# A change to a kernel

A Trainium2 kernel in raw Bass for eight cores. Each change is traced through the code before it is run; then its result is given, and at the end why.

## The inputs

From the reference program:

~~~python
D_MODEL = 2048
BATCH = 16
SEQ = 2048
DEPTH = 1
HEAD_DIM = 128
ATTN_PATTERNS = ((128, 1), (512, 4), (2048, 16))
N_GROUPS = len(ATTN_PATTERNS)
HEADS_PER_GROUP = 4
ATTN_QKV = N_GROUPS * HEADS_PER_GROUP * HEAD_DIM
ATTN_OUT = HEADS_PER_GROUP * HEAD_DIM
BLK = 128
CONV_WIDTH = 1024
CONV_K = 3
MEM_LEN = 256
MEM_HEADS = 4
MEM_HEAD_DIM = 256
MEM_W = MEM_HEADS * MEM_HEAD_DIM
N_BRANCH = 3
EPS = 1e-6
SPLIT_SIZES = (ATTN_QKV, ATTN_QKV, ATTN_QKV, ATTN_OUT,
               CONV_WIDTH, CONV_WIDTH, CONV_WIDTH, CONV_WIDTH,
               MEM_W, MEM_W, N_BRANCH * D_MODEL)
IN_COLS = int(sum(SPLIT_SIZES))
SPLIT_IDX = [int(i) for i in np.cumsum(SPLIT_SIZES)[:-1]]
kernel_name = "hybrid_dilated_attn_shortconv_memory_gated_merge"
def setup_inputs(seed: int = 0) -> dict:
    key = jax.random.key(seed)
    ks = jax.random.split(key, 16)
    f32 = jnp.float32
    def w(k, shape, fan_in):
        return jax.random.normal(k, shape, f32) * (fan_in ** -0.5)
    def gain(k, shape):
        return 1.0 + 0.02 * jax.random.normal(k, shape, f32)
    return {
        "x": jax.random.normal(ks[0], (BATCH, SEQ, D_MODEL), f32),
        "mem": jax.random.normal(ks[1], (BATCH, MEM_LEN, D_MODEL), f32),
        "norm_g": gain(ks[2], (D_MODEL,)),
        "mem_norm_g": gain(ks[3], (D_MODEL,)),
        "w_in": w(ks[4], (D_MODEL, IN_COLS), D_MODEL),
        "attn_q_norm": gain(ks[5], (N_GROUPS, HEAD_DIM)),
        "attn_k_norm": gain(ks[6], (N_GROUPS, HEAD_DIM)),
        "conv_w": w(ks[7], (CONV_K, CONV_WIDTH), CONV_K),
        "mem_w_kv": w(ks[8], (D_MODEL, 2 * MEM_W), D_MODEL),
        "mem_q_norm": gain(ks[9], (MEM_HEAD_DIM,)),
        "mem_k_norm": gain(ks[10], (MEM_HEAD_DIM,)),
        "w_br_attn": w(ks[11], (ATTN_OUT, D_MODEL), ATTN_OUT),
        "w_br_conv": w(ks[12], (CONV_WIDTH, D_MODEL), CONV_WIDTH),
        "w_br_mem": w(ks[13], (MEM_W, D_MODEL), MEM_W),
        "w_out": w(ks[14], (D_MODEL, D_MODEL), D_MODEL),
    }
~~~

## The kernel

This version passes the check below. Parts that the changes do not touch are left out, as marked.

~~~python
import contextlib
import numpy as np
import ml_dtypes
import concourse.bass as bass
import concourse.mybir as mybir
from concourse.bass_utils import run_bass_kernel_spmd
F32 = mybir.dt.float32
BF16 = mybir.dt.bfloat16
AF = mybir.ActivationFunctionType
ALU = mybir.AluOpType
S = 2048
D = 2048
NKC = 16
INC = 17408
EPS = 1e-6
NW = 6
DEPTH = NW - 1
C_Q, C_K, C_V, C_ZA = 0, 1536, 3072, 4608
C_CB, C_CC, C_CV, C_CZ = 5120, 6144, 7168, 8192
C_MQ, C_MZ, C_G = 9216, 10240, 11264
DIL = (1, 4, 16)
# ... lines 22 to 38 left out
        self.dry = dry
# ... lines 40 to 126 left out
def build(nseq=2, debug=False):
    nc = bass.Bass("TRN2", target_bir_lowering=False)
    def din(name, shape, dt=F32):
        return nc.dram_tensor(name, list(shape), dt, kind="ExternalInput").ap()
# ... lines 131 to 137 left out
    conv_w = din("conv_w", [3, 1024])
    mem_w_kv = din("mem_w_kv", [D, 2048])
    mem_q_norm = din("mem_q_norm", [256])
    mem_k_norm = din("mem_k_norm", [256])
    w_br_attn = din("w_br_attn", [512, D])
    w_br_conv = din("w_br_conv", [1024, D])
    w_br_mem = din("w_br_mem", [1024, D])
    w_out = din("w_out", [D, D])
# ... lines 146 to 151 stand in the diff
        dbg = nc.dram_tensor("dbg", [128, 36 * 2048], BF16, kind="ExternalOutput").ap()
    def dscr(name, nblk, nk):
        return nc.dram_tensor(name, [nblk, 128, nk, 128], BF16, kind="Internal").ap()
    ws = {
        "in": dscr("ws_in", 136, 16),
        "kv": dscr("ws_kv", 16, 16),
# ... lines 158 to 173 left out
    with es:
        def sb(name, shape, dt):
            return es.enter_context(nc.sbuf_tensor(name, list(shape), dt))
        hT = sb("hT", [128, 16, 2048], BF16)
        bo = sb("bo", [128, 20, 2048], BF16)
        Db = sb("Db", [128, 4, 2048], BF16)
        wp = sb("wp", [128, NW, 2048], BF16)
        tmp = sb("tmp", [128, 7, 512], F32)
        ub = sb("ub", [128, 2, 514], F32)
        ident = sb("ident", [128, 128], BF16)
# ... lines 184 to 189 stand in the diff
        gmq = sb("gmq", [128, 2], F32)
        gmk = sb("gmk", [128, 2], F32)
        cw = sb("cw", [128, 3, 8], F32)
        sml = sb("sml", [128, 16], F32)
        psb = [es.enter_context(nc.psum_tensor("ps%d" % i, [128, 512], F32)) for i in range(8)]
        def sem(name):
            return es.enter_context(nc.semaphore(name))
        eng_sems = {e: [sem("s_%s_%d" % (e, i)) for i in range(6)] for e in ("pe", "act", "dve", "pool")}
        eng_sems["sp"] = []
        ch_w = _Chan([sem("c_w%d" % i) for i in range(NW)])
# ... lines 200 to 205 left out
        def emit_all(P, plan):
            ps_idle = list(range(8))
            def ps_alloc():
                assert ps_idle, "all psum banks live"
                return ps_idle.pop(0)
            def ps_free(i):
                assert i not in ps_idle
                ps_idle.append(i)
            def PSB(i):
                return ("ps", i)
            def T(i):
                return tmp[:, i, :]
            def TB(i):
                return tmp[:, i, :].bitcast(BF16)
            def TK(i):
                return ("tmp", i)
            def BO(j, c=None):
                return ("bo", j) if c is None else ("bo", j, c)
            def mm(out, lhsT, rhs, start, stop, reads, writes):
                P.op("pe", lambda e: e.matmul(out, lhsT, rhs, start=start, stop=stop, skip_group_check=True),
                     reads, writes)
# ... lines 227 to 235 left out
            def tt(eng, out, in0, in1, op, reads, writes):
                P.op(eng, lambda e: e.tensor_tensor(out=out, in0=in0, in1=in1, op=op), reads, writes)
            def stt(out, in0, scalar, in1, op0, op1, reads, writes):
                P.op("dve", lambda e: e.scalar_tensor_tensor(out=out, in0=in0, scalar=scalar, in1=in1,
                                                             op0=op0, op1=op1), reads, writes)
            def ts(eng, out, in0, scalar1, op0, reads, writes):
                P.op(eng, lambda e: e.tensor_scalar(out=out, in0=in0, scalar1=scalar1, scalar2=None, op0=op0),
                     reads, writes)
            def cp(eng, out, in_, reads, writes):
                if eng == "act":
                    P.op("act", lambda e: e.activation(out=out, in_=in_, func=AF.Copy), reads, writes)
                else:
                    P.op(eng, lambda e: e.tensor_copy(out=out, in_=in_), reads, writes)
# ... lines 249 to 255 stand in the diff
            def w_issue(n):
                desc = plan[n]
                slot = n % NW
                off = 0
                for (name, j) in desc:
                    nk = wnk[name]
                    dst = wp[:, slot, off * 128:(off + nk) * 128]
# ... lines 263 to 266 left out
            def w_prefetch(limit):
                w_convert_upto(limit + CONV_AHEAD - NW)
                while wst["issued"] < min(len(plan), limit):
                    w_issue(wst["issued"])
                    wst["issued"] += 1
            def wget_group(descs, hold=0):
# ... lines 273 to 290 left out
            def wget(*desc):
                return wget_group([desc])[0]
            conv_done = set()
            def convert(name, j, gate):
# ... lines 295 to 297 left out
                dst = ws[name][j]
                src = wsrc[name][j // 4, j % 4] if name == "out" else wsrc[name][j]
                P.dma("pool", lambda e: e.dma_start(out=dst, in_=src), ch_cv, reads=gate, writes=[("ws", name, j)])
            def cdma(dst, src, key):
                P.dma("sp", lambda e: e.dma_start(out=dst, in_=src, allow_slow_non_contiguous=True), ch_c, writes=[key])
            def constants():
                with nc.allow_non_contiguous_dma(reason="tiny const loads"):
                    cdma(gq[:], attn_q_norm.rearrange("g e -> e g"), "gq")
# ... lines 306 to 311 stand in the diff
            if not P.dry:
                cdma(ident[:], c_ident, "ident")
                P.op("dve", lambda e: e.memset(ones[:], 1.0), writes=["ones"])
            def norm_transpose(tiles, xslots, eng, first):
                nx = len(xslots)
                xs = [bo[:, k:k + 2, :].rearrange("p a b -> p (a b)").bitcast(F32) for k in xslots]
                xk = [[BO(k), BO(k + 1)] for k in xslots]
                if first:
# ... lines 320 to 329 left out
                def gain(i):
# ... lines 331 to 345 left out
                def turned(i):
                    s = i % 2
                    dstT, col, dst_keys = tiles[i][2:5]
# ... lines 349 to 378 left out
            def HT(*cs):
                return [("hT", half, c) for half in range(2) for c in cs]
            def proj_fm(wv, wk, c):
                b_ = ps_alloc()
                for kc in range(NKC):
                    mm(psb[b_][:], wv[:, kc, :], hT[:, kc, c * 512:(c + 1) * 512], kc == 0, kc == NKC - 1,
                       [wk] + HT(c), [PSB(b_)])
                return b_
            def rms_a(banks, t_sq):
                sqv = TB(t_sq)
                for i, b_ in enumerate(banks):
                    act(sqv[:, i * 512:(i + 1) * 512], psb[b_][:], AF.Square, [], [PSB(b_), TK(t_sq)])
            def rms_b1(banks, t_sq):
                sqv = TB(t_sq)
                n = len(banks)
                sb_ = ps_alloc()
                for i in range(n):
# ... lines 396 to 407 stand in the diff
            def flush_pending():
                todo = pend[:]
                del pend[:]
# ... lines 411 to 417 stand in the diff
                rr["n"] += 1
                t_sq, t_r = (0, 1) if k == 0 else (5, 4)
# ... lines 420 to 426 stand in the diff
                act(T(t), psb[zb][:], AF.Exp, [], [PSB(zb), TK(t)], scale=-1.0)
                act(T(t), T(t), AF.Ln, [], [TK(t)], bias=1.0)
                act(T(t), T(t), AF.Exp, [], [TK(t)], scale=-1.0)
            ykeys = []
            MK = [("mT", k) for k in range(4)]
            MV = [("mT", k) for k in range(4, 8)]
            def memrows(si):
# ... lines 434 to 437 left out
            def norms(si, xslots, eng):
                mhT, MH = memrows(si)
                tiles = [(x[si, i * 128:(i + 1) * 128, :], norm_g, hT, i * 128, [[("hT", 0, i // 4)], [("hT", 1, i // 4)]])
                         for i in range(16)]
                tiles += [(mem[si, i * 128:(i + 1) * 128, :], mem_norm_g, mhT, i * 128, [MH, MH]) for i in range(2)]
                return norm_transpose(tiles, xslots, eng, si == 0)
            for si in range(nseq):
# ... lines 445 to 447 left out
                def mem_keys(mh):
                    banks = []
                    for e in range(2):
                        wv, wk = wget(("kv", mh * 2 + e))
                        b_ = ps_alloc()
# ... lines 453 to 457 left out
                    if not P.dry:
# ... lines 459 to 462 left out
                        sb_ = ps_alloc()
# ... lines 464 to 495 left out
                def convw(j):
                    return wget_group([[("in", (cb_ + j * 128) // 128)] for cb_ in (C_CZ, C_CB, C_CC, C_CV)])
                def conv_block(j, wts):
                    (wZ, kZ), (wB, kB), (wC, kC), (wV, kV) = wts
                    for c in range(4):
# ... lines 501 to 518 left out
                        tt("dve", u[:, 2:514], psb[bV][:], u[:, 2:514], ALU.mult, [], [PSB(bV), uk])
                        ps_free(bV)
                        if c < 3:
                            cp("pool", un[:, 0:2], u[:, 512:514], [uk], [unk])
                        ts("pool", T(2), u[:, 2:514], cw[:, 0, j:j + 1], ALU.mult, [uk, "cw"], [TK(2)])
                        stt(T(2), u[:, 1:513], cw[:, 1, j:j + 1], T(2), ALU.mult, ALU.add, [uk, "cw"], [TK(2)])
                        stt(T(2), u[:, 0:512], cw[:, 2, j:j + 1], T(2), ALU.mult, ALU.add, [uk, "cw"], [TK(2)])
# ... lines 526 to 734 stand in the diff
                MP = [[("mT", 12), ("mT", 13)], [("mT", 14), ("mT", 15)]]
                def mem_q(u):
                    qb = []
                    for e in range(2):
                        qb.append(proj_fm(u["wq"][e][0], u["wq"][e][1], u["c"]))
                        act(sqt[:, e * 512:(e + 1) * 512], psb[qb[e]][:], AF.Square, [], [PSB(qb[e])] + MSQ)
                    u["qb"] = qb
                def mem_rms(u):
                    sb_ = ps_alloc()
                    for e in range(2):
                        mm(psb[sb_][:], ones[:], sqt[:, e * 512:(e + 1) * 512], e == 0, e == 1, ["ones"] + MSQ,
                           [PSB(sb_)])
                    rms_b2(u["qb"], sb_, [gmq[:, 0:1], gmq[:, 1:2]], [mqt[:, 0:512], mqt[:, 512:1024]],
                           [MMQ, MMQ], 256, 0)
                def mem_scores(u):
                    mh = u["mh"]
# ... lines 751 to 756 left out
                    for mt in range(2):
                        act(pT[:, mt * 512:(mt + 1) * 512], psb[stb[mt]][:], AF.Exp, [], [PSB(stb[mt])] + pk,
                            scale=256 ** -0.5)
                        ps_free(stb[mt])
                def mem_values(u):
                    mh = u["mh"]
                    pk, pT = MP[u["n"] % 2], pts[u["n"] % 2]
                    mob = [ps_alloc(), ps_alloc()]
                    dnb = ps_alloc()
                    for mt in range(2):
                        mm(psb[dnb][:], ones[:], pT[:, mt * 512:(mt + 1) * 512], mt == 0, mt == 1, ["ones"] + pk,
                           [PSB(dnb)])
                    for e in range(2):
                        for mt in range(2):
                            mm(psb[mob[e]][:], mv[:, mt, mh * 256 + e * 128:mh * 256 + (e + 1) * 128],
                               pT[:, mt * 512:(mt + 1) * 512], mt == 0, mt == 1, MV + pk, [PSB(mob[e])])
# ... lines 773 to 817 stand in the diff
                    P.dma("sp", lambda e: e.dma_start(out=dbg[:, 0:16 * 2048], in_=hT[:].rearrange("p a b -> p (a b)")),
                          ch_st, reads=HT(0, 1, 2, 3), writes=["dbg0"])
                    P.dma("sp", lambda e: e.dma_start(out=dbg[:, 16 * 2048:36 * 2048],
                                                      in_=bo[:].rearrange("p a b -> p (a b)")),
                          ch_st, reads=[BO(j) for j in range(20)], writes=["dbg1"])
                mT = Db[:].rearrange("p a b -> p (a b)").rearrange("p (k t) -> p k t", t=512)
# ... lines 824 to 921 left out
        plan = emit_all(Prog(dry=True), None)
        P = Prog(dry=False)
        emit_all(P, plan)
        P.analyze(eng_sems)
        with nc.Block() as block:
            @block.tensor
            def _(e):
                P.emit("pe", e)
            @block.scalar
            def _(e):
                P.emit("act", e)
            @block.vector
            def _(e):
                P.emit("dve", e)
            @block.gpsimd
            def _(e):
                P.emit("pool", e)
            @block.sync
            def _(e):
                P.emit("sp", e)
    return nc
def _consts():
    bf = ml_dtypes.bfloat16
    k = np.arange(128)[:, None]
    q = np.arange(128)[None, :]
# ... lines 947 to 956 stand in the diff
           "mem_q_norm", "mem_k_norm", "w_br_attn", "w_br_conv", "w_br_mem", "w_out")
def kernel(**inputs):
    ncores = 8
    x = np.ascontiguousarray(np.asarray(inputs["x"], dtype=np.float32))
    mem = np.ascontiguousarray(np.asarray(inputs["mem"], dtype=np.float32))
    B = x.shape[0]
    nseq = B // ncores
# ... lines 964 to 974 left out
~~~

## The check

Each version is built for the chip and then run in the instruction-level simulator with its race detector on. The run must end, and the outputs must be finite and agree with the reference within bounds. A version can fail by a data race, a semaphore race, a deadlock, NaN or inf, wrong values, a read of memory that it has not written, or a refusal by the build. The simulator fills memory that was never written with NaN and refuses most reads of bytes that still belong to an earlier tile.

## Change 1, to the kernel above

~~~diff
--- before.py
+++ after.py
@@ -146,6 +146,7 @@
     c_ident = din("c_ident", [128, 128], BF16)
     c_m01 = din("c_m01", [128, 512], BF16)
     c_m2 = din("c_m2", [128, 512], BF16)
+    c_m0 = din("c_m0", [128, 512], BF16)
     y = nc.dram_tensor("y", [nseq, S, D], F32, kind="ExternalOutput").ap()
     dbg = None
     if debug:
@@ -184,6 +185,7 @@
         ones = sb("ones", [128, 128], BF16)
         m01 = sb("m01", [128, 512], BF16)
         m2 = sb("m2", [128, 512], BF16)
+        m0 = sb("m0", [128, 512], BF16)
         pc = sb("pc", [128, 1024], BF16)
         gq = sb("gq", [128, 3], F32)
         gk = sb("gk", [128, 3], F32)
@@ -249,7 +251,8 @@
             wst = {"req": [], "issued": 0, "consumed": 0, "conv": 0, "cap": NW, "gate": []}
             CONV_AHEAD = 32
             def w_convert_upto(n):
-                while wst["conv"] < min(len(plan), n, wst["cap"]):
+                paced = wst["cap"] + 3 * max(0, wst["consumed"] - NW) // 2
+                while wst["conv"] < min(len(plan), n, paced):
                     for (name, j) in plan[wst["conv"]]:
                         convert(name, j, wst["gate"])
                     wst["conv"] += 1
@@ -306,6 +309,7 @@
                     cdma(gk[:], attn_k_norm.rearrange("g e -> e g"), "gk")
                     cdma(m01[:], c_m01, "m01")
                     cdma(m2[:], c_m2, "m2")
+                    cdma(m0[:], c_m0, "m0")
                     cdma(cw[:], conv_w.rearrange("j (c p) -> p j c", p=128), "cw")
                     cdma(gmq[:], mem_q_norm.rearrange("(e p) -> p e", p=128), "gmq")
                     cdma(gmk[:], mem_k_norm.rearrange("(e p) -> p e", p=128), "gmk")
@@ -396,12 +400,13 @@
                     mm(psb[sb_][:], ones[:], sqv[:, i * 512:(i + 1) * 512], i == 0, i == n - 1,
                        ["ones", TK(t_sq)], [PSB(sb_)])
                 return sb_
-            def rms_b2(banks, sb_, gains, outs, out_keys, ndim, t_r):
+            def rms_b2(banks, sb_, gains, outs, out_keys, ndim, t_r, view=None):
+                view = view or (lambda a: a)
                 act(T(t_r), psb[sb_][:], AF.Ln, [], [PSB(sb_), TK(t_r)], scale=1.0 / ndim, bias=EPS)
                 ps_free(sb_)
                 act(T(t_r), T(t_r), AF.Exp, [], [TK(t_r)], scale=-0.5)
                 for i, b_ in enumerate(banks):
-                    stt(outs[i], psb[b_][:], gains[i], T(t_r), ALU.mult, ALU.mult,
+                    stt(outs[i], view(psb[b_][:]), gains[i], view(T(t_r)), ALU.mult, ALU.mult,
                         [TK(t_r)] + gains_keys, [PSB(b_)] + out_keys[i])
                     ps_free(b_)
             pend = []
@@ -411,7 +416,8 @@
                 for f in todo:
                     f()
             rr = {"n": 0}
-            def qk_chunk(wv, wk, c, gain, out, out_key):
+            def qk_chunk(wv, wk, c, gain, dst, out_key):
+                out, view = dst
                 b_ = proj_fm(wv, wk, c)
                 flush_pending()
                 k = rr["n"] % 2
@@ -420,7 +426,7 @@
                 rms_a([b_], t_sq)
                 def fin():
                     sb_ = rms_b1([b_], t_sq)
-                    rms_b2([b_], sb_, [gain], [out], [out_key], 128, t_r)
+                    rms_b2([b_], sb_, [gain], [out], [out_key], 128, t_r, view)
                 pend.append(fin)
             gains_keys = ["gq", "gk", "gmq", "gmk"]
             def silu_exp(zb, t):
@@ -526,209 +532,6 @@
                         tt("pool", bo[:, 4 + j, c * 512:(c + 1) * 512], T(2), T(3), ALU.mult, [TK(2), TK(3)],
                            [BO(4 + j)])
                         yield
-                MEMSTEPS = (((mem_keys, 0), (mem_keys, 1)), ((mem_keys, 2), (mem_keys, 3), (mem_vals, 0)),
-                            ((mem_vals, 1),))
-                for h in range(4):
-                    if si == 0 and h:
-                        for f_, k_ in MEMSTEPS[h - 1]:
-                            f_(k_)
-                    qT = [bo[:, 12 + g, :] for g in range(3)]
-                    kT = [bo[:, 15 + g, :] for g in range(3)]
-                    Vt = [v_.rearrange("p (j e) -> p j e", e=128) for v_ in (bo[:, 18, :], bo[:, 19, :], Db[:, 2, :])]
-                    VK = [[BO(18)], [BO(19)], [("mT", k_) for k_ in range(8, 12)]]
-                    szc = Db[:, 3, :]
-                    ZK = [("mT", k_) for k_ in range(12, 16)]
-                    if si == 0 and h == 0:
-                        wqk = wget_group([[("in", (cb_ + g * 512) // 128)] for g in range(3) for cb_ in (C_Q, C_K)],
-                                         hold=NW)
-                        if not P.dry:
-                            nrm = norms(0, (0, 2, 4, 6), "sp")
-                            next(nrm)
-                            constants()
-                            for i in range(4):
-                                next(nrm)
-                                next(nrm)
-                                w_prefetch(i + 1)
-                            next(nrm)
-                            for c in range(4):
-                                wst["gate"] = [("hT", 1, c)]
-                                wst["cap"] = NW + 2 * c if c < 3 else len(plan)
-                                w_convert_upto(CONV_AHEAD)
-                                for i, (wv, wk) in enumerate(wqk):
-                                    g, which = i // 2, i % 2
-                                    qk_chunk(wv, wk, c, (gq, gk)[which][:, g:g + 1],
-                                             (qT, kT)[which][g][:, c * 512:(c + 1) * 512],
-                                             [BO((12, 15)[which] + g)])
-                                    if c == 0:
-                                        w_prefetch(min(NW, i + 5))
-                                    if c == 3:
-                                        w_prefetch(NW + i + 1)
-                                    if 0 < i < 5:
-                                        next(nrm, None)
-                                    if i < 4:
-                                        next(nrm, None)
-                    for g in range(3):
-                        for which, cbase, dst, gn, gkey in ((0, C_Q, qT[g], gq, "gq"), (1, C_K, kT[g], gk, "gk")):
-                            if si == 0 and h == 0:
-                                continue
-                            wv, wk = wget(("in", (cbase + g * 512 + h * 128) // 128))
-                            if P.dry:
-                                continue
-                            for c in range(4):
-                                qk_chunk(wv, wk, c, gn[:, g:g + 1], dst[:, c * 512:(c + 1) * 512],
-                                         [BO((12 if which == 0 else 15) + g)])
-                        wv, wk = wget(("in", (C_V + g * 512 + h * 128) // 128))
-                        if P.dry:
-                            continue
-                        d = DIL[g]
-                        nbg_ = 16 // d
-                        for jg in range(4):
-                            b_ = ps_alloc()
-                            for jj in range(4):
-                                j = jg * 4 + jj
-                                r, blk = j // nbg_, j % nbg_
-                                st = blk * 128 * d + r
-                                for kc in range(NKC):
-                                    mm(psb[b_][:, jj * 128:(jj + 1) * 128], hT[:, kc, st:st + 127 * d + 1:d],
-                                       wv[:, kc, :], jj == 0 and kc == 0, jj == 3 and kc == NKC - 1,
-                                       [wk] + HT(*((jg,) if d == 1 else (jj,) if d == 4 else range(4))), [PSB(b_)])
-                            flush_pending()
-                            cp("act" if jg % 2 == 0 else "dve", Vt[g][:, jg * 4:(jg + 1) * 4, :],
-                               psb[b_][:].rearrange("p (j e) -> p j e", e=128), [], [PSB(b_)] + VK[g])
-                            ps_free(b_)
-                    wv, wk = wget(("in", (C_ZA + h * 128) // 128))
-                    if P.dry:
-                        convw(2 * h)
-                        convw(2 * h + 1)
-                        continue
-                    for c in range(4):
-                        b_ = proj_fm(wv, wk, c)
-                        flush_pending()
-                        silu_exp(b_, 2 + c % 2)
-                        tt("dve", szc[:, c * 512:(c + 1) * 512], psb[b_][:], T(2 + c % 2), ALU.mult, [TK(2 + c % 2)],
-                           [PSB(b_)] + ZK)
-                        ps_free(b_)
-                    P2 = [TB(6)[:, 0:1024], pc[:]]
-                    P2K = [TK(6), "pc"]
-                    def fronts2():
-                        out = []
-                        for i in range(4):
-                            sc = [(j * 128, 128, kT[2][:, r:2048:16], qT[2][:, r:2048:16])
-                                  for j, r in enumerate(range(4 * i, 4 * i + 4))]
-                            out.append((sc, P2[i // 2][:, (i % 2) * 512:(i % 2) * 512 + 512], P2K[i // 2], m2[:], "m2", 2))
-                        return out
-                    def back2(c):
-                        vals, sums = [], []
-                        for half in range(2):
-                            pv3 = P2[half].rearrange("p (r q) -> p r q", q=128)[:, :, c * 32:(c + 1) * 32]
-                            for j in range(8):
-                                r = half * 8 + j
-                                vals.append(([(r, 512, 16)], Vt[2][:, r, :], pv3[:, j, :], P2K[half]))
-                            sums.append(((half * 8, 8), pv3, P2K[half]))
-                        return vals, sums, 2
-                    def job0(c, p_, pv_, key):
-                        b0 = 4 * c + 2 * p_
-                        K = lambda b: kT[0][:, b * 128:(b + 1) * 128]
-                        Q = lambda b, n: qT[0][:, b * 128:(b + n) * 128]
-                        sc, vals = [], []
-                        o0 = 2 * p_ * 128
-                        if b0 >= 1:
-                            sc.append((0, 128, K(b0 - 1), Q(b0, 1)))
-                            vals.append(([(o0, o0 + 128, 1)], Vt[0][:, b0 - 1, :], pv_[:, 0:128], key))
-                        sc.append((128, 256, K(b0), Q(b0, 2)))
-                        sc.append((384, 128, K(b0 + 1), Q(b0 + 1, 1)))
-                        vals.append(([(o0, o0 + 256, 1)], Vt[0][:, b0, :], pv_[:, 128:384], key))
-                        vals.append(([(o0 + 128, o0 + 256, 1)], Vt[0][:, b0 + 1, :], pv_[:, 384:512], key))
-                        p4 = pv_.rearrange("p (a b q) -> p a b q", a=2, b=2)
-                        sums = [(slice(o0, o0 + 256), p4[:, :, 1, :], key)]
-                        if b0 >= 1:
-                            sums.append((slice(o0, o0 + 256), p4[:, :, 0, :], key))
-                        else:
-                            sums.append((slice(o0 + 128, o0 + 256), p4[:, 1, 0, :], key))
-                        return sc, (vals, sums, 0)
-                    def job1(c, p_, pv_, key):
-                        sc, vals = [], []
-                        for qi in range(2):
-                            r = 2 * p_ + qi
-                            qa = qT[1][:, c * 512 + r:(c + 1) * 512:4]
-                            for w_, kb in ((0, c - 1), (1, c)):
-                                if kb < 0:
-                                    continue
-                                col = (2 * qi + w_) * 128
-                                sc.append((col, 128, kT[1][:, kb * 512 + r:(kb + 1) * 512:4], qa))
-                                vals.append(([(r, 512, 4)], Vt[1][:, r * 4 + kb, :], pv_[:, col:col + 128], key))
-                        p4 = pv_.rearrange("p (a b q) -> p a b q", a=2, b=2)
-                        sums = [((2 * p_, 2), p4[:, :, w_, :], key) for w_ in ((0, 1) if c else (1,))]
-                        return sc, (vals, sums, 1)
-                    fronts, backs = [], []
-                    for f_ in fronts2():
-                        fronts.append(f_)
-                        backs.append(None)
-                    for c in range(4):
-                        for kind in range(4):
-                            slot_ = (0, 5, 1)[len(fronts) % 3]
-                            pv_ = TB(slot_)[:, 0:512]
-                            sc, bk = (job0 if kind < 2 else job1)(c, kind % 2, pv_, TK(slot_))
-                            fronts.append((sc, pv_, TK(slot_), m01[:], "m01", 0 if kind < 2 else 1))
-                            if kind == 3:
-                                backs.append((c, [bk, back2(c)], False, True))
-                            else:
-                                backs.append((c, [bk], kind == 0, False))
-                    cstate = {}
-                    def job_front(idx):
-                        sc, pv_, key, mask, mkey, g_ = fronts[idx]
-                        sb_ = ps_alloc()
-                        for ti, (o_, n_, ka, qa) in enumerate(sc):
-                            mm(psb[sb_][:, o_:o_ + n_], ka, qa, ti == 0, ti == len(sc) - 1,
-                               [BO(12 + g_), BO(15 + g_)], [PSB(sb_)])
-                        act(pv_, psb[sb_][:], AF.Exp, [], [PSB(sb_), key], scale=128 ** -0.5)
-                        ps_free(sb_)
-                        tt("dve", pv_, pv_, mask, ALU.mult, [mkey], [key])
-                    def job_back(idx):
-                        if backs[idx] is None:
-                            return
-                        c, parts, opens, closes = backs[idx]
-                        if opens:
-                            cstate[c] = (ps_alloc(), ps_alloc())
-                        numb, denb = cstate[c]
-                        for pi, (vals, sums, g_) in enumerate(parts):
-                            first, last = opens and pi == 0, closes and pi == len(parts) - 1
-                            for i, ((sl,), va, rhs, key) in enumerate(vals):
-                                mm(psb[numb][:, slice(*sl)], va, rhs, first and i == 0, last and i == len(vals) - 1,
-                                   [key] + VK[g_], [PSB(numb)])
-                            for i, (oc, rhs, key) in enumerate(sums):
-                                if isinstance(oc, tuple):
-                                    o_ = psb[denb][:].rearrange("p (q r) -> p r q", r=16 if g_ == 2 else 4)
-                                    o_ = o_[:, oc[0]:oc[0] + oc[1], :]
-                                elif oc.stop - oc.start == 256:
-                                    o_ = psb[denb][:, oc].rearrange("p (a q) -> p a q", a=2)
-                                else:
-                                    o_ = psb[denb][:, oc]
-                                mm(o_, ones[:], rhs, first and i == 0, last and i == len(sums) - 1,
-                                   [key, "ones"], [PSB(denb)])
-                        if closes:
-                            act(T(4), psb[denb][:], AF.Ln, [], [PSB(denb), TK(4)])
-                            ps_free(denb)
-                            act(T(4), T(4), AF.Exp, [], [TK(4)], scale=-1.0)
-                            tt("dve", T(4), T(4), szc[:, c * 512:(c + 1) * 512], ALU.mult, ZK, [TK(4)])
-                            tt("dve", bo[:, h, c * 512:(c + 1) * 512], psb[numb][:], T(4), ALU.mult, [TK(4)],
-                               [PSB(numb), BO(h)])
-                            ps_free(numb)
-                    flush_pending()
-                    NJ = len(fronts)
-                    def attention():
-                        for idx in range(NJ + 2):
-                            if idx < NJ:
-                                job_front(idx)
-                            if idx >= 2:
-                                job_back(idx - 2)
-                            yield
-                    steps = attention()
-                    for j in (2 * h, 2 * h + 1):
-                        for _ in conv_block(j, convw(j)):
-                            next(steps, None)
-                    for _ in steps:
-                        pass
                 sqt, mqt = Db[:, 2, 0:1024], Db[:, 2, 1024:2048]
                 pts = [Db[:, 3, 0:1024], Db[:, 3, 1024:2048]]
                 MSQ, MMQ = [("mT", 8), ("mT", 9)], [("mT", 10), ("mT", 11)]
@@ -773,45 +576,279 @@
                     act(T(1), psb[dnb][:], AF.Ln, [], [PSB(dnb), TK(1)])
                     ps_free(dnb)
                     u["mob"] = mob
+                def mem_z(u):
+                    u["zb"] = []
+                    for e in range(2):
+                        zb = proj_fm(u["wz"][e][0], u["wz"][e][1], u["c"])
+                        u["zb"].append(zb)
+                        act(T(2 + e), psb[zb][:], AF.Exp, [], [PSB(zb), TK(2 + e)], scale=-1.0)
+                        act(T(2 + e), T(2 + e), AF.Ln, [], [TK(2 + e)], bias=1.0)
                 def mem_gate(u):
                     mh, c = u["mh"], u["c"]
                     cs = slice(c * 512, (c + 1) * 512)
-                    zbs = []
                     for e in range(2):
-                        zb = proj_fm(u["wz"][e][0], u["wz"][e][1], c)
-                        zbs.append(zb)
                         t = 2 + e
-                        act(T(t), psb[zb][:], AF.Exp, [], [PSB(zb), TK(t)], scale=-1.0)
-                        act(T(t), T(t), AF.Ln, [], [TK(t)], bias=1.0)
                         tt("dve", T(t), T(t), T(1), ALU.add, [TK(1)], [TK(t)])
+                        act(T(t), T(t), AF.Exp, [], [TK(t)], scale=-1.0)
                     for e in range(2):
-                        t, zb, mb = 2 + e, zbs[e], u["mob"][e]
-                        act(T(t), T(t), AF.Exp, [], [TK(t)], scale=-1.0)
+                        t, zb, mb = 2 + e, u["zb"][e], u["mob"][e]
                         tt("dve", T(t), psb[zb][:], T(t), ALU.mult, [], [PSB(zb), TK(t)])
                         ps_free(zb)
                         tt("dve", bo[:, 12 + mh * 2 + e, cs], psb[mb][:], T(t), ALU.mult, [TK(t)],
                            [PSB(mb), BO(12 + mh * 2 + e)])
                         ps_free(mb)
-                prev = None
-                nun = 0
+                def mem_wq(mh, hold):
+                    return wget_group([[("in", (C_MQ + mh * 256 + e * 128) // 128)] for e in range(2)], hold=hold)
+                MEMSTEPS = (((mem_keys, 0), (mem_keys, 1)), ((mem_keys, 2), (mem_keys, 3), (mem_vals, 0)),
+                            ((mem_vals, 1),))
+                def qk_dst(g, which, row, c):
+                    if g == 0:
+                        if which:
+                            return row[:, c * 512:(c + 1) * 512], None
+                        v = row[:, c * 512:(c + 1) * 512].rearrange("p (b r i) -> p b i r", b=4, r=4)
+                        return v, lambda a: a.rearrange("p (b i r) -> p b i r", b=4, r=4)
+                    d = DIL[g]
+                    v = row.rearrange("p (r i) -> p i r", r=d)[:, c * 512 // d:(c + 1) * 512 // d, :]
+                    return v, lambda a: a.rearrange("p (i r) -> p i r", r=d)
+                for h in range(4):
+                    if si == 0 and h:
+                        for f_, k_ in MEMSTEPS[h - 1]:
+                            f_(k_)
+                    qT = [bo[:, 12 + g, :] for g in range(3)]
+                    kT = [bo[:, 15 + g, :] for g in range(3)]
+                    Vt = [v_.rearrange("p (j e) -> p j e", e=128) for v_ in (bo[:, 18, :], bo[:, 19, :], Db[:, 2, :])]
+                    VK = [[BO(18)], [BO(19)], [("mT", k_) for k_ in range(8, 12)]]
+                    szc = Db[:, 3, :]
+                    ZK = [("mT", k_) for k_ in range(12, 16)]
+                    if si == 0 and h == 0:
+                        wqk = wget_group([[("in", (cb_ + g * 512) // 128)] for g in range(3) for cb_ in (C_Q, C_K)],
+                                         hold=NW)
+                        if not P.dry:
+                            nrm = norms(0, (0, 2, 4, 6), "sp")
+                            next(nrm)
+                            constants()
+                            for i in range(4):
+                                next(nrm)
+                                next(nrm)
+                                w_prefetch(i + 1)
+                            next(nrm)
+                            for c in range(4):
+                                wst["gate"] = [("hT", 1, c)]
+                                wst["cap"] = NW + 1 + 3 * c
+                                w_convert_upto(CONV_AHEAD)
+                                for i, (wv, wk) in enumerate(wqk):
+                                    g, which = i // 2, i % 2
+                                    qk_chunk(wv, wk, c, (gq, gk)[which][:, g:g + 1],
+                                             qk_dst(g, which, (qT, kT)[which][g], c),
+                                             [BO((12, 15)[which] + g)])
+                                    if c == 0:
+                                        w_prefetch(min(NW, i + 5))
+                                    if c == 3:
+                                        w_prefetch(NW + i + 1)
+                                    if 0 < i < 5:
+                                        next(nrm, None)
+                                    if i < 4:
+                                        next(nrm, None)
+                    for g in range(3):
+                        for which, cbase, dst, gn, gkey in ((0, C_Q, qT[g], gq, "gq"), (1, C_K, kT[g], gk, "gk")):
+                            if si == 0 and h == 0:
+                                continue
+                            wv, wk = wget(("in", (cbase + g * 512 + h * 128) // 128))
+                            if P.dry:
+                                continue
+                            for c in range(4):
+                                qk_chunk(wv, wk, c, gn[:, g:g + 1], qk_dst(g, which, dst, c),
+                                         [BO((12 if which == 0 else 15) + g)])
+                        wv, wk = wget(("in", (C_V + g * 512 + h * 128) // 128))
+                        if P.dry:
+                            continue
+                        d = DIL[g]
+                        nbg_ = 16 // d
+                        for jg in range(4):
+                            b_ = ps_alloc()
+                            for jj in range(4):
+                                j = jg * 4 + jj
+                                r, blk = j // nbg_, j % nbg_
+                                st = blk * 128 * d + r
+                                for kc in range(NKC):
+                                    mm(psb[b_][:, jj * 128:(jj + 1) * 128], hT[:, kc, st:st + 127 * d + 1:d],
+                                       wv[:, kc, :], jj == 0 and kc == 0, jj == 3 and kc == NKC - 1,
+                                       [wk] + HT(*((jg,) if d == 1 else (jj,) if d == 4 else range(4))), [PSB(b_)])
+                            flush_pending()
+                            cp("act" if jg % 2 == 0 else "dve", Vt[g][:, jg * 4:(jg + 1) * 4, :],
+                               psb[b_][:].rearrange("p (j e) -> p j e", e=128), [], [PSB(b_)] + VK[g])
+                            ps_free(b_)
+                    wv, wk = wget(("in", (C_ZA + h * 128) // 128))
+                    if P.dry:
+                        convw(2 * h)
+                        convw(2 * h + 1)
+                        if h == 3:
+                            mem_wq(0, 4)
+                        continue
+                    for c in range(4):
+                        b_ = proj_fm(wv, wk, c)
+                        flush_pending()
+                        silu_exp(b_, 2 + c % 2)
+                        tt("dve", szc[:, c * 512:(c + 1) * 512], psb[b_][:], T(2 + c % 2), ALU.mult, [TK(2 + c % 2)],
+                           [PSB(b_)] + ZK)
+                        ps_free(b_)
+                    P2 = [TB(6)[:, 0:1024], pc[:]]
+                    P2K = [TK(6), "pc"]
+                    def fronts2():
+                        out = []
+                        for i in range(4):
+                            sc = [(j * 128, 128, kT[2][:, r * 128:(r + 1) * 128], qT[2][:, r * 128:(r + 1) * 128])
+                                  for j, r in enumerate(range(4 * i, 4 * i + 4))]
+                            out.append((sc, P2[i // 2][:, (i % 2) * 512:(i % 2) * 512 + 512], P2K[i // 2], m2[:], "m2", 2))
+                        return out
+                    def by_class(b, r0, n):
+                        return b[:, r0 * 128:(r0 + n) * 128]
+                    def by_block(b, b0, n):
+                        return b.rearrange("p (r b i) -> p b r i", r=4, b=4)[:, b0:b0 + n]
+                    def back2(c):
+                        vals, sums = [], []
+                        for half in range(2):
+                            pv3 = P2[half].rearrange("p (r q) -> p r q", q=128)[:, :, c * 32:(c + 1) * 32]
+                            for j in range(8):
+                                r = half * 8 + j
+                                pos = slice(r % 4 * 128 + r // 4, (r % 4 + 1) * 128, 4)
+                                vals.append((lambda b, pos=pos: b[:, pos], Vt[2][:, r, :], pv3[:, j, :], P2K[half]))
+                                sums.append((lambda b, pos=pos: b[:, pos], pv3[:, j, :], P2K[half]))
+                        return vals, sums, 2
+                    def job0(c, p_, pv_, key):
+                        b0 = 4 * c + 2 * p_
+                        K = lambda b: kT[0][:, b * 128:(b + 1) * 128]
+                        Q = lambda b, n: qT[0][:, b * 128:(b + n) * 128]
+                        B = lambda b, n: lambda a: by_block(a, b, n)
+                        sc, vals = [], []
+                        o0 = 2 * p_
+                        pb = pv_.rearrange("p (b r i) -> p b r i", b=4, r=4)
+                        if b0 >= 1:
+                            sc.append((0, 128, K(b0 - 1), Q(b0, 1)))
+                            vals.append((B(o0, 1), Vt[0][:, b0 - 1, :], pb[:, 0:1], key))
+                        sc.append((128, 256, K(b0), Q(b0, 2)))
+                        sc.append((384, 128, K(b0 + 1), Q(b0 + 1, 1)))
+                        vals.append((B(o0, 2), Vt[0][:, b0, :], pb[:, 1:3], key))
+                        vals.append((B(o0 + 1, 1), Vt[0][:, b0 + 1, :], pb[:, 3:4], key))
+                        sums = [(B(o0, 2), pb[:, 1:4:2], key)]
+                        if b0 >= 1:
+                            sums.append((B(o0, 2), pb[:, 0:3:2], key))
+                        else:
+                            sums.append((B(o0 + 1, 1), pb[:, 2:3], key))
+                        return sc, (vals, sums, 0)
+                    def job1(c, p_, pv_, key):
+                        sc, vals = [], []
+                        for qi in range(2):
+                            r = 2 * p_ + qi
+                            qa = qT[1][:, r * 512 + c * 128:r * 512 + (c + 1) * 128]
+                            for w_, kb in ((0, c - 1), (1, c)):
+                                if kb < 0:
+                                    continue
+                                col = (2 * qi + w_) * 128
+                                sc.append((col, 128, kT[1][:, r * 512 + kb * 128:r * 512 + (kb + 1) * 128], qa))
+                                vals.append((lambda a, r=r: by_class(a, r, 1), Vt[1][:, r * 4 + kb, :],
+                                             pv_[:, col:col + 128], key))
+                        p4 = pv_.rearrange("p (a b q) -> p a b q", a=2, b=2)
+                        sums = [(lambda a: by_class(a, 2 * p_, 2).rearrange("p (a q) -> p a q", a=2), p4[:, :, w_, :], key)
+                                for w_ in ((0, 1) if c else (1,))]
+                        return sc, (vals, sums, 1)
+                    fronts, backs = [], []
+                    for f_ in fronts2():
+                        fronts.append(f_)
+                        backs.append(None)
+                    for c in range(4):
+                        for kind in range(4):
+                            slot_ = (0, 5, 1)[len(fronts) % 3]
+                            pv_ = TB(slot_)[:, 0:512]
+                            sc, bk = (job0 if kind < 2 else job1)(c, kind % 2, pv_, TK(slot_))
+                            fronts.append((sc, pv_, TK(slot_), *((m0[:], "m0", 0) if kind < 2 else (m01[:], "m01", 1))))
+                            if kind == 3:
+                                backs.append((c, [bk, back2(c)], False, True))
+                            else:
+                                backs.append((c, [bk], kind == 0, False))
+                    cstate = {}
+                    def job_front(idx):
+                        sc, pv_, key, mask, mkey, g_ = fronts[idx]
+                        sb_ = ps_alloc()
+                        for ti, (o_, n_, ka, qa) in enumerate(sc):
+                            mm(psb[sb_][:, o_:o_ + n_], ka, qa, ti == 0, ti == len(sc) - 1,
+                               [BO(12 + g_), BO(15 + g_)], [PSB(sb_)])
+                        act(pv_, psb[sb_][:], AF.Exp, [], [PSB(sb_), key], scale=128 ** -0.5)
+                        ps_free(sb_)
+                        tt("dve", pv_, pv_, mask, ALU.mult, [mkey], [key])
+                    def job_back(idx):
+                        if backs[idx] is None:
+                            return
+                        c, parts, opens, closes = backs[idx]
+                        if opens:
+                            cstate[c] = (ps_alloc(), ps_alloc())
+                        numb, denb = cstate[c]
+                        for pi, (vals, sums, g_) in enumerate(parts):
+                            first, last = opens and pi == 0, closes and pi == len(parts) - 1
+                            for i, (pos, va, rhs, key) in enumerate(vals):
+                                mm(pos(psb[numb][:]), va, rhs, first and i == 0, last and i == len(vals) - 1,
+                                   [key] + VK[g_], [PSB(numb)])
+                            for i, (pos, rhs, key) in enumerate(sums):
+                                mm(pos(psb[denb][:]), ones[:], rhs, first and i == 0, last and i == len(sums) - 1,
+                                   [key, "ones"], [PSB(denb)])
+                        if closes:
+                            act(T(4), psb[denb][:], AF.Ln, [], [PSB(denb), TK(4)])
+                            ps_free(denb)
+                            act(T(4), T(4), AF.Exp, [], [TK(4)], scale=-1.0)
+                            t4 = T(4).rearrange("p (r i) -> p r i", r=4)
+                            turn = lambda a: a[:, c * 512:(c + 1) * 512].rearrange("p (i r) -> p r i", r=4)
+                            tt("dve", t4, t4, turn(szc), ALU.mult, ZK, [TK(4)])
+                            tt("dve", turn(bo[:, h, :]), psb[numb][:].rearrange("p (r i) -> p r i", r=4), t4, ALU.mult, [TK(4)],
+                               [PSB(numb), BO(h)])
+                            ps_free(numb)
+                    flush_pending()
+                    NJ = len(fronts)
+                    def attention():
+                        for idx in range(NJ + 2):
+                            if idx < NJ:
+                                job_front(idx)
+                            if idx >= 2:
+                                job_back(idx - 2)
+                            yield
+                    steps = attention()
+                    for j in (2 * h, 2 * h + 1):
+                        wc = convw(j)
+                        if j == 7:
+                            wqs = mem_wq(0, 4)
+                        for n_, _ in enumerate(conv_block(j, wc)):
+                            next(steps, None)
+                            if j == 7 and n_ == 10:
+                                prev = {"n": 0, "mh": 0, "c": 0, "wq": wqs}
+                                mem_q(prev)
+                            elif j == 7 and n_ == 12:
+                                mem_rms(prev)
+                            elif j == 7 and n_ == 14:
+                                mem_scores(prev)
+                    for _ in steps:
+                        pass
+                nun = 1
                 for mh in range(4):
-                    wqs = wget_group([[("in", (C_MQ + mh * 256 + e * 128) // 128)] for e in range(2)],
-                                     hold=2 if mh else 0)
-                    wzs = wget_group([[("in", (C_MZ + mh * 256 + e * 128) // 128)] for e in range(2)], hold=4)
+                    if mh:
+                        wqs = mem_wq(mh, 2)
+                    wzs = wget_group([[("in", (C_MZ + mh * 256 + e * 128) // 128)] for e in range(2)],
+                                     hold=4 if mh else 2)
                     if P.dry:
                         continue
                     for c in range(4):
+                        if mh == 0 and c == 0:
+                            prev["wz"] = wzs
+                            continue
                         u = {"n": nun, "mh": mh, "c": c, "wq": wqs, "wz": wzs}
                         nun += 1
                         mem_q(u)
-                        if prev is not None:
-                            mem_values(prev)
+                        mem_values(prev)
                         mem_rms(u)
-                        if prev is not None:
-                            mem_gate(prev)
+                        mem_z(prev)
+                        mem_gate(prev)
                         mem_scores(u)
                         prev = u
                 if not P.dry:
+                    mem_z(prev)
                     mem_values(prev)
                     mem_gate(prev)
                 if debug and si == 0 and not P.dry:
@@ -947,10 +984,13 @@
     prev = (k >= q).astype(np.float32)
     cur = (k <= q).astype(np.float32)
     m01 = np.concatenate([prev, cur, prev, cur], axis=1)
+    turn = np.arange(128).reshape(32, 4).T.reshape(-1)
+    m0 = np.concatenate([prev[:, turn], cur[:, turn], prev[:, turn], cur[:, turn]], axis=1)
     m2 = np.concatenate([cur, cur, cur, cur], axis=1)
     return {
         "c_ident": np.eye(128, dtype=np.float32).astype(bf),
         "c_m01": m01.astype(bf),
+        "c_m0": m0.astype(bf),
         "c_m2": m2.astype(bf),
     }
 _WNAMES = ("norm_g", "mem_norm_g", "w_in", "attn_q_norm", "attn_k_norm", "conv_w", "mem_w_kv",
~~~

### Trace

1. Hunks in order.
 - DRAM input `c_m0` [128,512] bf16, and SBUF `m0`, 1024 B per partition.
 - `w_convert_upto`: limit becomes `paced`, from `wst["cap"]` and `wst["consumed"]`.
 - `constants`: one more `cdma`, key "m0".
 - `rms_b2`, `qk_chunk`: a `view` on PSUM and `T(t_r)`, with rearranged outputs.
 - Head loop moved below the memory helpers. qT/kT orders, numerator/denominator column order, job0, job1, back2 and the close all change.
 - `mem_z` split from `mem_gate`. First memory unit runs inside `conv_block(7)`. `mem_wq(0, 4)` is requested early.
 - `_consts`: `m0`, with `turn`.

2. Space, in bytes per partition: hT 65536, bo 81920, Db 16384, wp 24576, tmp 14336 give 202752. ub 4112 gives 206864; ident and ones 512 give 207376. m01, m2, m0 3072 give 210448; pc 2048 gives 212496. gq 12, gk 12, gmq 8, gmk 8, cw 96, sml 64 give 212696. The SBUF page of the Trainium skill gives about 208 KiB usable. With every small tensor rounded to 32 bytes the sum is 212800, leaving very little. It fits on the printed tensors, narrowly; constants that the builder places itself cannot be counted here.

3. Can `paced` leave a weight unconverted when `w_issue` reads it? Early prefetches reach 4 with cap 6. At c=0 cap is 7 and the limit is at most 6. At c=3 cap is 6+1+9 = 16 and `w_prefetch(NW + i + 1)` ends at 12. Later, assuming a prefetch reaches at most consumed+6: consumed 6 gives 16 against 12, 7 gives 17 against 13, 20 gives 37 against 26. The gap only grows, so conversion stays ahead. `w_prefetch` converts before issuing. The body of `wget_group` is left out.

4. q order for group 0: `"p (b r i) -> p b i r"` with b=4, r=4, i=32. Source token b*128+4i+r lands at b*128+32r+i. Mask: `turn` reshapes 0..127 to (32,4) and transposes, so position 32r+i holds 4i+r. Query columns of `m0` match; key rows stay natural, as kT[0] does.

5. Groups 1 and 2: dst is `"p (r i) -> p i r"` sliced on i. d=4, c=1: i 128..255, class r at r*512+i, token 4i+r. job1 reads `r * 512 + c * 128`, tokens 512c+r+4i', correct. d=16, c=3: i 96..127, position r*128+i. fronts2 reads `r * 128:(r + 1) * 128`, the whole class. V blocks in Vt[1] are numbered r*4+kb as before, key order identical.

6. Numerator columns: r*128+i for token 4i+r of the chunk. `by_block` gives col r*128+32b+i, token 128b+4i+r, matching step 4. `by_class` gives r*128..r*128+127, matching job1. back2, r=6: slice(2*128+1, 384, 4), 32 columns 257+4q; token 4*(1+4q)+2 = 16q+6, correct. r=15: slice(387, 512, 4), last 511, token 511 = 16*31+15. Correct.

7. job0 segments: columns 0 prev(b0), 1 cur(b0), 2 prev(b0+1), 3 cur(b0+1). `pb[:, 1:3]` with K(b0) goes to blocks o0, o0+1. Sums take `1:4:2` and `0:3:2`; at b0=0 `2:3` goes to o0+1. Each query gets each key block once. At c=0 the unwritten score segment is exponentiated but no values or sums read it.

8. Accumulation: only the first matmul of numb and of denb in kind 0 has start. The PSUM page of the Trainium skill says a later matmul overwrites where the bit is clear and adds where it is set, by column for outputs on all 128 partitions. Chunk c=0, kind 0: the first write covers blocks 0 and 1 in all r; `B(o0 + 1, 1)` adds to block 1; kind 1 overwrites blocks 2 and 3; job1 and back2 then add. One group per bank, so nobody else's bits are cleared.

9. Operand shapes. Matmul output at n=2 is b step 32, r step 128, i step 1, three free dims inside one bank; 256 elements on both sides. The DVE close is two free dims with f32 PSUM read once. The group-0 q write by `scalar_tensor_tensor` has output dims 128x4, 1x32, 32x4, three free dims that do not merge; its inputs are contiguous. Is that encodable? The DVE state page says the tensor_tensor layout with three 3-D patterns has no immediate, so the STT layout, which needs a scalar, may be narrower. The Trainium skill does not give the STT layout. This stays an open risk toward a build refusal; no printed line settles it.

10. Close: `T(4)` holds log then reciprocal of denb in (r i). `turn(szc)` views tokens as r, i with step 4; the result goes to `turn(bo[:, h, :])`, restoring token order. Only one PSUM input is used, and the keys are unchanged.

11. Early memory unit. Attention has NJ = 4+16 = 20 fronts and 22 steps. Some conv yields are left out; n_ == 14 needs at least 15 per block, and four per c give 16. Then j=6 runs 16 steps and j=7 completes the 22nd at n_=5. `mem_q` at n_=10 writes Db row 2 (mT 8, 9) after the last read of Vt[2] in program order, and those keys order the engines. `mem_scores` at n_=14 writes mT 12, 13 after szc's last read. `mem_rms` uses T(0), already free of attention data; the printed conv lines use T(2), T(3).

12. Banks. At n_=10 attention holds none; mem_q holds two, mem_rms one more, beside conv's at most four if each of its projections is live: seven of eight. Scores take two after qb is freed. Steady loop: qb 2, mob 2, dnb 1 is five; then mem_rms frees qb, mem_z brings mob plus zb to four, and gate frees all. The tail, z then values, peaks at five.

13. Weights. Dry order is ZA, convw(6), convw(7), mem_wq(0); the real order is the same. Four held plus two equals six slots. mh=0: wz with hold 2 keeps wq. mh=1: wq with hold 2 keeps the previous wz, then wz with hold 4 keeps both. `prev["wz"]` is set before `mem_z(prev)`. After the last unit, mem_z runs before any later request.

14. Gate math: T(2+e) = ln(1+exp(-z)), plus T(1) = ln(den), negated exp, times z and mob. mem_values(prev) writes T(1) before mem_gate(prev) in both loop and tail. nun starts at 1 and the early unit is 0, so pT halves alternate and mem_scores(u) never overwrites the half that mem_values(prev) is using.

15. `m0` is loaded under key "m0" and every job0 front names that key in its mask read; DVE therefore waits for the DMA. `_consts` supplies it; the lines in `kernel` that pass it are left out.

16. Weighing: indices, masks, banks, weight slots and pacing all close. Open are the three-free-dim output of the group-0 q write, the narrow slack, and the hidden yield count, all pointing to a refusal if anything. The riskiest new access is the permuted q/numerator order, closed by `by_block` and `turn` agreeing on token 4i+r. The forecast is a pass.

Verdict before the run: it passes the check (chance of passing: 75 in 100).

### Result

The version was refused by the build.

~~~text
AssertionError: scalar_tensor_tensor: out lowers to [[40960, 128], [128, 4], [1, 32], [32, 4]], which has 3 free dimensions of more than one element; the compiler back end takes at most two besides the partition dimension (contiguous dimensions merge: slice or rearrange the operand so that they do, or issue one scalar_tensor_tensor per outer index) (the compiler back end: "ScalarTensorTensor instruction requires 2D or 3D inputs")
  line 970, in build: @block.vector
  line 972, in _: P.emit("dve", e)
  line 122, in emit: inst = o.fn(eng)
  line 241, in <lambda>: P.op("dve", lambda e: e.scalar_tensor_tensor(out=out, in0=in0, scalar=scalar, in1=in1,
~~~

## Trying a fix

Step 9 left this fault open. The message's [128, 4], [1, 32], [32, 4] are b, i and r of the group-0 q output from `qk_dst`; `scalar_tensor_tensor` takes two free dimensions. One instruction per b drops the first; reordering only moves the third dimension to the inputs.

~~~diff
--- before.py
+++ after.py
@@ -401,12 +401,13 @@
                        ["ones", TK(t_sq)], [PSB(sb_)])
                 return sb_
-            def rms_b2(banks, sb_, gains, outs, out_keys, ndim, t_r, view=None):
-                view = view or (lambda a: a)
+            def rms_b2(banks, sb_, gains, outs, out_keys, ndim, t_r, views=None):
                 act(T(t_r), psb[sb_][:], AF.Ln, [], [PSB(sb_), TK(t_r)], scale=1.0 / ndim, bias=EPS)
                 ps_free(sb_)
                 act(T(t_r), T(t_r), AF.Exp, [], [TK(t_r)], scale=-0.5)
                 for i, b_ in enumerate(banks):
-                    stt(outs[i], view(psb[b_][:]), gains[i], view(T(t_r)), ALU.mult, ALU.mult,
-                        [TK(t_r)] + gains_keys, [PSB(b_)] + out_keys[i])
+                    parts = list(zip(outs[i], views)) if views else [(outs[i], lambda a: a)]
+                    for out, view in parts:
+                        stt(out, view(psb[b_][:]), gains[i], view(T(t_r)), ALU.mult, ALU.mult,
+                            [TK(t_r)] + gains_keys, [PSB(b_)] + out_keys[i])
                     ps_free(b_)
             pend = []
@@ -418,5 +419,5 @@
             rr = {"n": 0}
             def qk_chunk(wv, wk, c, gain, dst, out_key):
-                out, view = dst
+                outs, views = zip(*dst)
                 b_ = proj_fm(wv, wk, c)
                 flush_pending()
@@ -427,5 +428,5 @@
                 def fin():
                     sb_ = rms_b1([b_], t_sq)
-                    rms_b2([b_], sb_, [gain], [out], [out_key], 128, t_r, view)
+                    rms_b2([b_], sb_, [gain], [outs], [out_key], 128, t_r, views)
                 pend.append(fin)
             gains_keys = ["gq", "gk", "gmq", "gmk"]
@@ -605,10 +606,11 @@
                     if g == 0:
                         if which:
-                            return row[:, c * 512:(c + 1) * 512], None
-                        v = row[:, c * 512:(c + 1) * 512].rearrange("p (b r i) -> p b i r", b=4, r=4)
-                        return v, lambda a: a.rearrange("p (b i r) -> p b i r", b=4, r=4)
+                            return [(row[:, c * 512:(c + 1) * 512], lambda a: a)]
+                        return [(row[:, c * 512 + b * 128:c * 512 + (b + 1) * 128].rearrange("p (r i) -> p i r", r=4),
+                                 lambda a, b=b: a[:, b * 128:(b + 1) * 128].rearrange("p (i r) -> p i r", r=4))
+                                for b in range(4)]
                     d = DIL[g]
                     v = row.rearrange("p (r i) -> p i r", r=d)[:, c * 512 // d:(c + 1) * 512 // d, :]
-                    return v, lambda a: a.rearrange("p (i r) -> p i r", r=d)
+                    return [(v, lambda a: a.rearrange("p (i r) -> p i r", r=d))]
                 for h in range(4):
                     if si == 0 and h:
~~~

Each group-0 q write becomes four instructions whose output has two free dimensions, 32 and 4; together they cover the same 512 columns in the order `m0` and `by_block` expect. The bank is freed only after the fourth. TensorE and ScalarE emission preceded the refusal, and the close's DVE operands have at most two free dimensions. The remaining risk is a hidden fault in the simulated run, such as the early memory unit or the pacing. Chance of passing: 86 in 100.

The patched version passed the check.

The pass confirms that four instructions per group 0 query chunk satisfy the build and keep the values within bounds; the patched version was not run on a chip. The patch cures the fault for the check and keeps the new query order. It gives up only the single write per chunk. Every printed caller of `qk_chunk` goes through the new list form, and `mem_rms` keeps the plain one; no other printed place needs mending.

## Why change 1 failed

The deciding rule comes from the build's refusal: an operand of this instruction, here its output, may keep at most two free dimensions after contiguous ones merge, and contiguous inputs do not excuse the output. Before the change `qk_chunk` was given plain slices such as `dst[:, c * 512:(c + 1) * 512]`, whose 512 elements are one contiguous free dimension, so the limit never came into play.

On a chip. The build refuses this version, so no program exists and nothing reaches a chip.

The trace in hindsight. Step 9 reached the right place and wrote "three free dims that do not merge", asked "Is that encodable?", and left it as "an open risk toward a build refusal". Step 16 then ranked that risk below the closed items and forecast a pass at 75. The operand was certain on every schedule, being built for each group 0 query chunk, so it needed more weight. The printed code showed a contrast: the other visible `stt` outputs use at most two free dimensions, as `qk_dst` does for d = 4 and 16. That contrast warned without proving a limit; the limit itself had to be known.

The recounted sums stand: 212696 bytes, 212800 rounded, cap 16 against prefetch 12, and token 16q+6. The slack in step 2 was no fault: the patched version adds no buffer and passes. The hidden yield count, also listed as open, is untouched by the patch. Step 16 was wrong to say that it too points to a refusal: with only 13 or 14 yields `mem_scores(prev)` would be skipped at `n_ == 14`, nothing printed would stop the build, and `mem_values(prev)` would read a `pT` half without the first unit's scores.

To carry over. When a change gives `scalar_tensor_tensor` a permuted operand, output or input, write its steps and counts, merge what is contiguous, and treat a third remaining free dimension as a build refusal, even where the other operands merge.
